# A change to a kernel

A Trainium2 kernel in Tile for eight cores. Each change is traced through the code before it is run; then its result is given, and at the end why.

## The inputs

From the reference program:

~~~python
D_MODEL = 1024
BATCH = 1
SEQ = 512
DEPTH = 2
GRID_W = 64
MEM_LEN = 256
HEAD_DIM = 64
NA_HEADS = 6
NA_WIDTH = NA_HEADS * HEAD_DIM
HY_WIDTH = 256
DIL_HEADS = 6
DIL_WIDTH = DIL_HEADS * HEAD_DIM
MIX_WIDTH = NA_WIDTH + HY_WIDTH + DIL_WIDTH
IN_COLS = 3 * MIX_WIDTH
NA_ROWS = 8
NA_COLS = 16
HY_SHORT = 3
HY_BANDS = 16
HY_EMB = 2 * HY_BANDS + 1
HY_FILTER_W = 64
HY_SHORT_DECAY_PCT = 0.3
HY_LONG_DECAY_PCT = 1.5
HY_TARGET = 1e-2
DIL_CONFIGS = ((128, 1), (512, 4), (2048, 16))
T5_BUCKETS = 32
T5_MAX_DIST = 1024
XA_HEADS = 4
XA_HEAD_DIM = D_MODEL // XA_HEADS
FFN_HIDDEN = 2816
RMS_EPS = 1e-6
NEG_INF = -1e30
FFN1_PRE, FFN1_POST, MIX_PRE, MIX_GROUP, MIX_POST, XA_PRE, XA_MEM, XA_POST, FFN2_PRE, FFN2_POST = range(10)
N_NORMS = 10
kernel_name = "hybrid_natten_hyena_dilated_encoder"
~~~

The reference program's inputs, by name, type and shape, before any split over the cores:

~~~text
x: bfloat16 [1, 512, 1024]
mem: bfloat16 [1, 256, 1024]
norm_g: bfloat16 [2, 10, 1024]
w_in: bfloat16 [2, 1024, 3072]
w_out: bfloat16 [2, 1024, 1024]
na_rpb: bfloat16 [2, 6, 15, 31]
t5_table: bfloat16 [32, 6]
hy_conv_w: bfloat16 [2, 3, 768]
hy_conv_b: bfloat16 [2, 768]
hy_f_w1: bfloat16 [2, 33, 64]
hy_f_b1: bfloat16 [2, 64]
hy_f_w2: bfloat16 [2, 64, 64]
hy_f_b2: bfloat16 [2, 64]
hy_f_w3: bfloat16 [2, 64, 64]
hy_f_b3: bfloat16 [2, 64]
hy_f_w4: bfloat16 [2, 64, 512]
hy_freq: bfloat16 [2, 64]
hy_decay: bfloat16 [2, 512]
hy_skip: bfloat16 [2, 256]
xa_wq: bfloat16 [2, 1024, 1024]
xa_wkv: bfloat16 [2, 1024, 2048]
xa_wo: bfloat16 [2, 1024, 1024]
ffn_w_in: bfloat16 [2, 2, 1024, 5632]
ffn_w_out: bfloat16 [2, 2, 2816, 1024]
~~~

## The kernel

This version passes the check below. Parts that the changes do not touch are left out, as marked.

~~~python
import math
import ml_dtypes
import numpy as np
import concourse.bass as bass
from concourse import mybir
F32 = mybir.dt.float32
BF = mybir.dt.bfloat16
AF = mybir.ActivationFunctionType
ALU = mybir.AluOpType
AX = mybir.AxisListType
GROUPS = [list(range(8))]
ALL = ("core_a", "core_b", "hbm")
NEG = -1e30
EPS = 1e-6
L = 512
def input_shard_spec():
    return {
        "x": (None, ALL, None),
        "ffn_w_out": (None, None, ALL, None),
    }
def _bf(a):
    return np.ascontiguousarray(np.asarray(a, np.float32).astype(ml_dtypes.bfloat16))
def _t5_bucket(rel):
    half, exact = 16, 8
    n = np.abs(rel)
    far = exact + (np.log(np.maximum(n, 1) / exact) / math.log(1024 / exact) * (half - exact)).astype(np.int32)
    far = np.minimum(far, half - 1)
    return (np.where(rel > 0, half, 0) + np.where(n < exact, n, far)).astype(np.int32)
def _constants():
# ... lines 30 to 39 left out
    C, S = np.cos(ang), np.sin(ang)
    def tiles(a):
        return a.reshape(4, 128, 512).transpose(1, 0, 2)
    c["dft"] = _bf(np.concatenate([tiles(C), tiles(S), tiles(C.T), tiles(S.T)], axis=1))
    tl = np.linspace(0.0, 1.0, L, dtype=np.float32)[:, None]
    bands = np.linspace(1e-4, 15, 16, dtype=np.float32)[None, :]
    a = np.float32(2.0 * math.pi / L) * np.arange(L, dtype=np.float32)[:, None] * bands
    z = np.concatenate([tl, np.cos(a), -np.sin(a)], axis=-1).astype(np.float32)
    c["zfeat"] = np.ascontiguousarray(z.T)
    c["tneg"] = np.ascontiguousarray(-tl[:, 0].reshape(4, 128).T)
    r = np.arange(15)[:, None]
    e = np.arange(128)[None, :]
# ... lines 52 to 66 left out
    m = np.concatenate([m[::-1], m[::-1]], axis=0)
    c["namask"] = _bf(np.stack([m if i < 6 else np.zeros_like(m) for i in range(8)]))
    return c
def kernel(tc, ins, outs):
# ... lines 71 to 74 left out
    ENG = mybir.EngineType
# ... lines 76 to 80 left out
    ):
        def ld(o, i):
            return nc.sync.dma_start(out=o, in_=i)
        def ldp(o, i):
            return nc.gpsimd.dma_start(out=o, in_=i)
        def mm(name="mm"):
            return pp.tile([128, 512], F32, name=name, tag="mm", bufs=5)
        def sm(name="sm"):
            return pp.tile([128, 512], F32, name=name, tag="sm", bufs=1)
        def tpt(shape, dt=BF):
            return pp.tile(shape, dt, name="tp", tag="tp", bufs=2)
        xb = [cp.tile([128, 256], BF, name="xb%d" % a) for a in range(2)]
        def load_x(a):
            xsrc = ins["x"][0]
            ld(xb[a][:], bass.AP(tensor=xsrc.tensor, offset=xsrc.offset + a * 32 * 1024, ap=[[256, 4], [1024, 32], [1, 256]]))
        ng = ins["norm_g"]
        gv = {}
        def load_g(l, *ns):
            for n in ns:
                t = sp.tile([128, 256], BF, name="gv", tag="gv", bufs=8)
                src = ng[l, n:n + 1, :]
                ld(t[:], bass.AP(tensor=src.tensor, offset=src.offset, ap=[[256, 4], [0, 32], [1, 256]]))
                gv[l, n] = t
        load_x(0)
        pair = cp.tile([128, 128], F32, name="pair")
# ... lines 106 to 108 left out
        idfl = cp.tile([128, 256], BF, name="idfl")
        ld(idfl[:], cst["idfl"][:, :])
        ident, flip = idfl[:, 0:128], idfl[:, 128:256]
        def load_wi(l, i, gate=False):
            wi = wp.tile([128, 8, 704], BF, name="wi", tag="wi", bufs=2)
            if gate:
                nc.vector.memset(wi[0:1, 0, 0:2], 0.0)
            wsrc = ins["ffn_w_in"][l, i].rearrange("(kt p) c -> p kt c", p=128)
            for part in range(2):
                for gu in range(2):
                    for h in range(2):
                        k0 = h * 4 + part * 2
                        ld(wi[:, k0:k0 + 2, gu * 352:(gu + 1) * 352],
                           wsrc[:, k0:k0 + 2, bass.ds(pid * 352 + gu * 2816, 352)])
            return wi
        def load_wo(l, i):
            wo = wp.tile([128, 3, 1024], BF, name="wo", tag="wo", bufs=2)
            src = ins["ffn_w_out"][l, i]
            for m, R in enumerate((128, 128, 96)):
                for c in range(2):
                    ld(wo[0:R, m, c * 512:(c + 1) * 512], src[m * 128:m * 128 + R, c * 512:(c + 1) * 512])
            return wo
        def load_ffn(l, i, gate=False):
            return load_wi(l, i, gate), load_wo(l, i)
        def load_mix(l):
            wm = wp.tile([128, 8, 480], BF, name="wm", tag="wm", bufs=1)
# ... lines 135 to 145 left out
        def load_sq(late, name, src):
            w = late.tile([128, 8, 1024], BF, name=name, tag=name, bufs=1)
            s = src.rearrange("(kt p) c -> p kt c", p=128)
            for k in range(8):
                for c in range(2):
                    ld(w[:, k, c * 512:(c + 1) * 512], s[:, k, c * 512:(c + 1) * 512])
            return w
        CC = {}
        def send(o, i, **kw):
            s = CC["sems"].pop(0)
            inc = CC["cc"].remote_dma_broadcast_einops(o, i, remote_sem=s, **kw)
            CC["cc"].wait_inc(s, inc, acquire=[o])
        def collective(outs_, n):
            CC["ctx"] = tc.collective(replica_groups=GROUPS, shared_outs=outs_, sems=n)
            CC["cc"] = CC["ctx"].__enter__()
            CC["sems"] = list(CC["cc"].sems)
        def end_collective():
            CC["ctx"].__exit__(None, None, None)
        evs = [[cp.tile([128, 8, 256], BF, name="ev%d%d" % (k, a)) for a in range(2)] for k in range(2)]
        recv = [cp.tile([128, 8, 256], BF, name="recv%d" % a) for a in range(2)]
        yrA = cp.tile([64, 8, 96], BF, name="yrA")
        yrB = cp.tile([64, 8, 64], BF, name="yrB")
        Mx = cp.tile([128, 8, 1024], BF, name="Mx")
        Vx = cp.tile([128, 8, 1024], BF, name="Vx")
        mhalf = cp.tile([128, 3], F32, name="mhalf")
        nc.vector.memset(mhalf[:], -0.5)
        X = [cp.tile([128, 256], F32, name="X%d" % a) for a in range(2)]
        res = [xb[0], xb[1]]
        def rpow(ss, dst_name="r"):
            st = pp.tile([128, 1], F32, name="st", tag="sm", bufs=1)
            nc.tensor.matmul(st[:], lhsT=pair[:], rhs=ss[:], start=True, stop=True)
            e = sp.tile([128, 1], F32, name="e")
            nc.vector.tensor_scalar(out=e[:], in0=st[:], scalar1=EPS, scalar2=None, op0=ALU.add)
            r = sp.tile([128, 1], F32, name="r")
            nc.gpsimd.tensor_tensor(out=r[:], in0=e[:], in1=mhalf[:, 0:1], op=ALU.pow)
            return r
        def post_steps(f, a, l, n, fscale, gscale, dst=None, fine=False):
            ss = sp.tile([128, 1], F32, name="ss")
            junk = sp.tile([128, 256], BF, name="junk")
            nc.scalar.activation(out=junk[:], in_=f[:, 0:256], func=AF.Square, scale=fscale / 32.0, accum_out=ss[:])
            fg = sp.tile([128, 256], F32, name="fg", tag="fg", bufs=2)
            nc.vector.scalar_tensor_tensor(out=fg[:], in0=f[:, 0:256], scalar=gscale, in1=gv[l, n][:], op0=ALU.mult, op1=ALU.mult)
            yield
            r = rpow(ss)
            if fine:
                yield
            d = X[a] if dst is None else dst
            nc.vector.scalar_tensor_tensor(out=d[:], in0=fg[:], scalar=r[:], in1=res[a][:], op0=ALU.mult, op1=ALU.add)
            res[a] = X[a]
        def pre_steps(a, l, n, box, fine=False):
            ss = sp.tile([128, 1], F32, name="ss")
            junk = sp.tile([128, 256], BF, name="junk")
            nc.vector.scalar_tensor_tensor(out=junk[:], in0=res[a][:], scalar=1.0 / 1024, in1=res[a][:], op0=ALU.mult, op1=ALU.mult, accum_out=ss[:])
            xg = sp.tile([128, 256], F32, name="xg", tag="fg", bufs=2)
            nc.vector.tensor_tensor(out=xg[:], in0=res[a][:], in1=gv[l, n][:], op=ALU.mult)
            yield
            r = rpow(ss)
            if fine:
                yield
            u = sp.tile([128, 256], BF, name="u", tag="u", bufs=2)
            nc.vector.tensor_scalar(out=u[:], in0=xg[:], scalar1=r[:], scalar2=None, op0=ALU.mult)
            yield
            box.append(transpose2(u, nc.vector.tensor_copy))
        def transpose2(u, copy):
            tp = tpt([128, 2, 128])
            for j in range(2):
                nc.tensor.transpose(tp[:, j, :], u[:, j * 128:(j + 1) * 128], ident)
            uT = sp.tile([128, 2, 128], BF, name="uT", tag="uT", bufs=3)
            copy(out=uT[:], in_=tp[:])
            return uT
        def pre_gather(a, l, n, ev, fine=False):
            box = []
            yield from pre_steps(a, l, n, box, fine)
            send(ev[a][:], box[0][:].rearrange("p a b -> p (a b)"), repeat="R p f -> S p R f")
        def evt(e, j, q):
            return e[:, :, j * 128 + q * 32:j * 128 + q * 32 + 32]
        def run(gen):
            for _ in gen or ():
                pass
        def merge(bulk, chain, at):
            for n, _ in enumerate(bulk):
                for _ in range(at.count(n)):
                    next(chain, None)
            run(chain)
        def both(*a, **k):
            run(both_steps(*a, **k))
        def both_steps(g0, g1, lag=0, rest_later=False):
            gens = [g0, g1]
            live = [True, True]
            for _ in range(lag):
                live[0] = live[0] and next(g0, "end") != "end"
                yield
            while live[0]:
                for k in range(2):
                    if live[k]:
                        live[k] = next(gens[k], "end") != "end"
                        yield
            if not rest_later:
                yield from g1
        ROWS = (128, 128, 96)
        def ffn_bulk(a, ev, wts, recv, hooks={}):
            def hook(k):
                for f in hooks.get((a, k), ()):
                    f()
            wi, wo = wts
            hT = sp.tile([128, 3, 2, 8, 16], BF, name="hT", tag="hT", bufs=2)
            for m in range(3):
                R = ROWS[m]
                acc = mm("acc")
                for gu in range(2):
                    c0 = gu * 352 + m * 128
                    n = 0
                    for j in range(2):
                        for q in range(4):
                            nc.tensor.matmul(acc[0:R, gu * 256:gu * 256 + 256], lhsT=wi[:, q * 2 + j, c0:c0 + R],
                                             rhs=evt(ev[a], j, q), start=(n == 0), stop=(n == 7))
                            n += 1
                    yield
                    if gu == 1:
                        th = sp.tile([128, 256], F32, name="th")
                        nc.scalar.activation(out=th[0:R, :], in_=acc[0:R, 0:256], func=AF.Tanh, scale=0.5)
                        aa = sp.tile([128, 256], F32, name="a")
                        nc.vector.scalar_tensor_tensor(out=aa[0:R, :], in0=th[0:R, :], scalar=1.0, in1=acc[0:R, 0:256], op0=ALU.add, op1=ALU.mult)
                        nc.vector.tensor_tensor(
                            out=hT[0:R, m].rearrange("p t s i -> p s t i"),
                            in0=aa[0:R, :].rearrange("p (s t i) -> p s t i", s=8, t=2),
                            in1=acc[0:R, 256:512].rearrange("p (s t i) -> p s t i", s=8, t=2), op=ALU.mult)
                    hook("g%d" % (m * 2 + gu))
                    if gu == 1:
                        yield
            part = sp.tile([128, 8, 256], BF, name="part%d" % a, tag="part%d" % a, bufs=1)
            pv = part[:].rearrange("p (q t) d -> p q t d", t=2)
            os = []
            def out_mm(n, ms):
                dh, tt = n // 2, n % 2
                for m in ms:
                    R = ROWS[m]
                    nc.tensor.matmul(os[n][:], lhsT=hT[0:R, m, tt].rearrange("p s i -> p (s i)"),
                                     rhs=wo[0:R, m, dh * 512:(dh + 1) * 512], start=(m == 0), stop=(m == 2))
            for n in range(3):
                os.append(mm("o"))
                out_mm(n, (0, 1))
            yield
            for n in range(4):
                dh, tt = n // 2, n % 2
                if n == 3:
                    os.append(mm("o"))
                out_mm(n, (2,) if n < 3 else (0, 1, 2))
                dst = pv[:, 2 * dh:2 * dh + 2, tt, :]
                ov = os[n][:].rearrange("p (q d) -> p q d", q=2)
                if tt == 0:
                    nc.scalar.copy(out=dst, in_=ov)
                else:
                    nc.vector.tensor_copy(out=dst, in_=ov)
                hook("o%d" % n)
                if tt == 1:
                    send(recv[a][dh * 64:(dh + 1) * 64], part[:, 4 * dh:4 * dh + 4, :], rearrange="R (S i) m d -> S (m i) R d")
                yield
            hook("end")
        def ffn_sum(a, l, npost, recv, dst=None):
            f = mm("f")
            for r8 in range(8):
                nc.tensor.matmul(f[:, 0:256], lhsT=ident, rhs=recv[a][:, r8, :], start=(r8 == 0), stop=(r8 == 7))
            yield from post_steps(f, a, l, npost, 0.5, 0.25, dst, fine=True)
        def ffn_chain(a, l, npost, recv, nl, npre, ev):
            yield from ffn_sum(a, l, npost, recv)
            yield from pre_gather(a, nl, npre, ev, fine=True)
        WA, WB = [], []
        msk = cp.tile([128, 64], BF, name="msk")
        P = {}
        def bias_loads(pr):
            na = pr.tile([90, 2, 128], BF, name="na_tab", bufs=1)
# ... lines 318 to 320 left out
            t5 = pr.tile([34, 6], BF, name="t5", bufs=1)
            nc.gpsimd.memset(t5[:], 1.0)
            ld(t5[0:32, :], ins["t5_table"][:, :])
            oh = pr.tile([34, 1920], BF, name="oh", tag="oh", bufs=1)
            ld(oh[:], cst["onehot"][:, :])
            ld(msk[:], cst["namask"][bass.ds(pid, 1)].rearrange("o p c -> (o p) c"))
            T = [nc.dram_tensor("bias_tab%d" % l, [12, 15, 128], BF) for l in range(2)]
            P.update(t5=t5, oh=oh, T=T, na=na, dt=pr.tile([6, 1920], BF, name="dil_tab", tag="dt", bufs=1))
        def bias_tab(q):
            o = sm("tab")
            nc.tensor.matmul(o[0:6, 0:480], lhsT=P["t5"][:], rhs=P["oh"][:, q * 480:(q + 1) * 480], start=True, stop=True)
            nc.vector.tensor_copy(out=P["dt"][:, q * 480:(q + 1) * 480], in_=o[0:6, 0:480])
        def bias_write():
            for l in range(2):
                ld(P["T"][l][0:6].rearrange("h r c -> (h r) c"), P["na"][:, l, :])
                ld(P["T"][l][6:12].rearrange("h r c -> h (r c)"), P["dt"][:])
        def bias_read():
            T = P["T"]
            for l in range(2):
                wa = cp.tile([128, 14, 64], BF, name="WA%d" % l)
# ... lines 341 to 344 left out
            wb = cp.tile([128, 10, 64], BF, name="WB")
# ... lines 346 to 350 left out
        BT = {}
        def bias_flip(l):
            t = WA[l]
            for c in range(2):
                o = pp.tile([128, 512], F32, name="flip", tag="tp", bufs=2)
                ov = o[:, 0:448].rearrange("p (a b) -> p a b", a=7)
                nc.tensor.matmul(ov, lhsT=flip, rhs=WA[l][:, c * 7:c * 7 + 7, :], start=True, stop=False)
                nc.tensor.matmul(ov, lhsT=flip, rhs=msk[:].unsqueeze(1).broadcast_to([128, 7, 64]), start=False, stop=True)
                nc.scalar.mul(out=t[:, c * 7:c * 7 + 7, :], in_=ov, mul=-1.0)
            BT["A", l] = t
        def bias_flip_b():
            t = WB[0]
            for c in range(2):
                o = pp.tile([128, 512], F32, name="flip", tag="tp", bufs=2)
                ov = o[:, 0:320].rearrange("p (a b) -> p a b", a=5)
                nc.tensor.matmul(ov, lhsT=flip, rhs=WB[0][:, c * 5:c * 5 + 5, :], start=True, stop=True)
                nc.scalar.mul(out=t[:, c * 5:c * 5 + 5, :], in_=ov, mul=-1.0)
            BT["B"] = t
        dft = cp.tile([128, 16, 512], BF, name="dft")
        cw = cp.tile([96, 2, 4], F32, name="cw")
        G1 = [cp.tile([128, 2, 4, 32], F32, name="G1_%d" % l) for l in range(2)]
        G2 = [cp.tile([128, 2, 4, 32], F32, name="G2_%d" % l) for l in range(2)]
        def dft_loads():
            for q in range(16):
                ld(dft[:, q, :], cst["dft"][:, q, :])
        def hy_loads(pr):
            zf = pr.tile([33, 512], F32, name="zf", bufs=1)
            ld(zf[:], cst["zfeat"][:, :])
            w1b = pr.tile([33, 2, 64], BF, name="w1b", bufs=1)
            ld(w1b[:], ins["hy_f_w1"].rearrange("l k n -> k l n"))
            bfv = pr.tile([128, 4], BF, name="bfv", bufs=1)
            for q, nm in enumerate(("hy_f_b1", "hy_f_b2", "hy_f_b3", "hy_freq")):
                ld(bfv[:, q:q + 1], ins[nm].rearrange("l (n o) -> (l n) o", o=1))
            P.update(h=zf, bfv=bfv, w1b=w1b)
        def hy_casts1(pr):
            fb = pr.tile([128, 4], F32, name="fb", bufs=1)
            nc.gpsimd.tensor_copy(out=fb[:], in_=P["bfv"][:])
            w1 = pr.tile([33, 128], F32, name="w1", bufs=1)
            nc.gpsimd.tensor_copy(out=w1[:], in_=P["w1b"][:].rearrange("k l n -> k (l n)"))
            P.update(fb=fb, w=[w1])
        def hy_loads2(pr):
            for nm in ("hy_f_w2", "hy_f_w3"):
                b = pr.tile([128, 128], BF, name=nm + "b", bufs=1)
# ... lines 394 to 397 left out
            w4b = pr.tile([128, 2, 2, 32], BF, name="w4b", bufs=1)
# ... lines 399 to 401 left out
            tneg = pr.tile([128, 4], F32, name="tneg", bufs=1)
            ldp(tneg[:], cst["tneg"][:, :])
            decb = pr.tile([128, 2, 2, 32], BF, name="decb", bufs=1)
            skb = pr.tile([128, 2, 32], BF, name="skb", bufs=1)
# ... lines 406 to 409 left out
            cwb = pr.tile([96, 2, 3], BF, name="cwb", bufs=1)
            cbb = pr.tile([96, 2], BF, name="cbb", bufs=1)
# ... lines 412 to 417 left out
        def hy_casts(pr):
            for nm in ("hy_f_w2", "hy_f_w3"):
                f = pr.tile([128, 128], F32, name=nm + "f", bufs=1)
                nc.gpsimd.tensor_copy(out=f[:], in_=P[nm][:])
                P["w"].append(f)
            w4 = pr.tile([128, 128], F32, name="w4", bufs=1)
            nc.gpsimd.tensor_copy(out=w4[:], in_=P["w4b"][:].rearrange("k a b c -> k (a b c)"))
            nc.gpsimd.tensor_copy(out=cw[:, :, 0:3], in_=P["cwb"][:])
            nc.gpsimd.tensor_copy(out=cw[:, :, 3:4], in_=P["cbb"][:].unsqueeze(2))
            sk = pr.tile([128, 2, 32], F32, name="sk", bufs=1)
            nc.gpsimd.tensor_scalar(out=sk[:], in0=P["skb"][:], scalar1=1.0 / 512, scalar2=None, op0=ALU.mult)
            P.update(w4=w4, sk=sk)
        def hy_decay(pr):
            absd = pr.tile([128, 128], F32, name="absd", bufs=1)
            dv = P["decb"][:].rearrange("p a b c -> p (a b c)")
            nc.vector.scalar_tensor_tensor(out=absd[:], in0=dv, scalar=-1.0, in1=dv, op0=ALU.mult, op1=ALU.max)
            E = pr.tile([128, 4, 128], F32, name="hyE", bufs=1)
            for tt in range(4):
                nc.scalar.activation(out=E[:, tt, :], in_=absd[:], func=AF.Exp, scale=P["tneg"][:, tt:tt + 1])
            P.update(E=E)
        def hy_mlp_a(pr, q):
            o = sm("mlp")
            nc.tensor.matmul(o[:], lhsT=P["w"][q][:], rhs=P["h"][:], start=True, stop=True)
            y = pr.tile([128, 512], F32, name="mlpy", tag="oh", bufs=1)
            nc.vector.tensor_scalar(out=y[:], in0=o[:], scalar1=P["fb"][:, q:q + 1], scalar2=P["fb"][:, 3:4], op0=ALU.add, op1=ALU.mult)
            k = pr.tile([128, 512], F32, name="mlpk", bufs=1)
            nc.vector.tensor_scalar(out=k[:], in0=y[:], scalar1=1.0 / (2 * math.pi), scalar2=12582912.0, op0=ALU.mult, op1=ALU.add)
            nc.vector.tensor_scalar(out=k[:], in0=k[:], scalar1=12582912.0, scalar2=None, op0=ALU.subtract)
            nc.vector.scalar_tensor_tensor(out=y[:], in0=k[:], scalar=-2 * math.pi, in1=y[:], op0=ALU.mult, op1=ALU.add)
            yc = pr.tile([128, 512], F32, name="mlpc", tag="hyhd", bufs=1)
            nc.vector.tensor_scalar(out=yc[:], in0=y[:], scalar1=math.pi, scalar2=-math.pi, op0=ALU.min, op1=ALU.max)
            P["y"] = yc
        def hy_mlp_b(pr):
            h = pr.tile([128, 512], F32, name="mlph", bufs=1)
            nc.scalar.activation(out=h[:], in_=P["y"][:], func=AF.Sin)
            P["h"] = h
        def hy_w4(pr):
            hd = pr.tile([128, 4, 2, 2, 32], F32, name="hyhd", tag="hyhd", bufs=1)
            hs = pr.tile([128, 2, 4, 64], BF, name="hyhs", bufs=1)
            o = mm("h4")
            for tt in range(4):
                nc.tensor.matmul(o[:, tt * 128:(tt + 1) * 128], lhsT=P["h"][:, tt * 128:(tt + 1) * 128], rhs=P["w4"][:], start=True, stop=True)
            nc.vector.tensor_tensor(out=hd[:].rearrange("p t a b c -> p (t a b c)"), in0=o[:], in1=P["E"][:].rearrange("p t c -> p (t c)"), op=ALU.mult)
            nc.vector.memset(hd[0:1, 0, :, 1, :], 0.0)
# ... lines 462 to 466 left out
        def hy_F():
            hs, sk = P["hs"], P["sk"]
            F = mm("Frs")
# ... lines 470 to 475 left out
            for l in range(2):
                fr = Fv[:, 0, :, l, :]
                fs = Fv[:, 1, :, l, :]
                for q in range(2):
                    nc.vector.scalar_tensor_tensor(out=G1[l][:, q], in0=fr, scalar=1.0 / 512, in1=sk[:, l, :].unsqueeze(1).broadcast_to([128, 4, 32]),
                                                   op0=ALU.mult, op1=ALU.add)
                    nc.scalar.mul(out=G2[l][:, q], in_=fs, mul=(-1.0 if q == 0 else 1.0) / 512)
        def mem_loads(pr):
            mb = pr.tile([128, 1024], BF, name="memb", bufs=1)
            src = ins["mem"][0]
            for c in range(2):
                ld(mb[:, c * 512:(c + 1) * 512], src[bass.ds((pid % 2) * 128, 128), c * 512:(c + 1) * 512])
            gm = []
            for l in range(2):
                g = pr.tile([128, 8], BF, name="gm%d" % l, bufs=1)
                ld(g[:], ng[l, 6].rearrange("(k p) -> p k", p=128))
                gm.append(g)
            P.update(mb=mb, gm=gm)
        def mem_norm(pr):
            mb = P["mb"]
            ms = pr.tile([128, 1], F32, name="memss", bufs=1)
            mn = pr.tile([128, 1024], BF, name="memn", tag="memn", bufs=1)
            nc.scalar.activation(out=mn[:], in_=mb[:], func=AF.Square, scale=1.0 / 32, accum_out=ms[:])
            nc.vector.tensor_scalar(out=ms[:], in0=ms[:], scalar1=EPS, scalar2=None, op0=ALU.add)
            mr = pr.tile([128, 1], F32, name="memr", bufs=1)
            nc.gpsimd.tensor_tensor(out=mr[:], in0=ms[:], in1=mhalf[:, 0:1], op=ALU.pow)
            nc.vector.tensor_scalar(out=mn[:], in0=mb[:], scalar1=mr[:], scalar2=None, op0=ALU.mult)
            P["mn"] = mn
            P["mT"] = pr.tile([128, 8, 128], BF, name="memT", bufs=1)
        def mem_T(k):
            tp = pp.tile([128, 4, 128], BF, name="memtp", tag="tp", bufs=2)
            for kk in range(4):
                nc.tensor.transpose(tp[:, kk, :], P["mn"][:, (k + kk) * 128:(k + kk + 1) * 128], ident)
            nc.vector.tensor_copy(out=P["mT"][:, k:k + 4, :], in_=tp[:])
        mg1 = cp.tile([128, 8, 128], BF, name="memg1")
        def mem_g(pr, l):
            mg = pr.tile([128, 8, 128], BF, name="memg0", tag="memn", bufs=1) if l == 0 else mg1
            nc.gpsimd.tensor_tensor(out=mg[:], in0=P["mT"][:], in1=P["gm"][l][:].unsqueeze(2).broadcast_to([128, 8, 128]), op=ALU.mult)
            P["mg%d" % l] = mg
        def xa_tiles():
            k0 = wp.tile([128, 8, 704], BF, name="kt0", tag="wi", bufs=2)[:].rearrange("p a b -> p (a b)")
            k1 = wp.tile([128, 3, 1024], BF, name="kt1", tag="wo", bufs=2)[:].rearrange("p a b -> p (a b)")
            v = lambda t: t.rearrange("p (k c) -> p k c", k=8)
            return dict(wk=v(k0[:, 0:2048]), wv=v(k0[:, 2048:4096]), wq=v(k1[:, 0:2048]), qt=[v(k0[:, 4096:5120]), v(k1[:, 2048:3072])])
        def xa_loads(l, V):
            for nm, src, off in (("wq", ins["xa_wq"], 0), ("wk", ins["xa_wkv"], 0), ("wv", ins["xa_wkv"], 1024)):
                w = src[l].rearrange("(kt p) c -> p kt c", p=128)
                for k in range(0, 8, 2):
                    ld(V[nm][:, k:k + 2, :], w[:, k:k + 2, bass.ds((pid // 2) * 256 + off, 256)])
        def xa_wo_load(l, late, V):
            w = late.tile([128, 2, 1024], BF, name="wov", tag="wov", bufs=1)
            for c in range(2):
                for h in range(2):
                    ld(w[:, c, h * 512:(h + 1) * 512], ins["xa_wo"][l][bass.ds((pid // 2) * 256 + c * 128, 128), h * 512:(h + 1) * 512])
            V["wo"] = w
        def xa_q(V):
            for c in range(2):
                tp = pp.tile([128, 8, 128], BF, name="qtp", tag="tp", bufs=2)
                for k in range(8):
                    nc.tensor.transpose(tp[:, k, :], V["wq"][:, k, c * 128:(c + 1) * 128], ident)
                (nc.scalar.copy if c == 0 else nc.vector.tensor_copy)(out=V["qt"][c], in_=tp[:])
                yield
        def xa_k(l, V):
            o = mm("kps")
            for w in range(2):
                for c in range(2):
                    for k in range(8):
                        nc.tensor.matmul(o[:, (w * 2 + c) * 128:(w * 2 + c + 1) * 128], lhsT=V["wv" if w else "wk"][:, k, c * 128:(c + 1) * 128],
                                         rhs=P["mg%d" % l][:, k, :], start=(k == 0), stop=(k == 7))
            kT = sp.tile([128, 2, 128], BF, name="xkT", bufs=1)
            nc.scalar.mul(out=kT[:], in_=o[:, 0:256].rearrange("p (c m) -> p c m", c=2), mul=1.0 / 16)
            vT = sp.tile([128, 2, 128], BF, name="xvT", bufs=1)
            nc.vector.tensor_copy(out=vT[:], in_=o[:, 256:512].rearrange("p (c m) -> p c m", c=2))
            V.update(kT=kT, vT=vT)
        def xa_m(V):
            V["M"] = sp.tile([128, 8, 256], BF, name="xM", tag="part0", bufs=1)[:].rearrange("p a b -> p (a b)")[:, 0:1024]
            for h in range(2):
                o = mm("mps")
                for k in range(4):
                    for c in range(2):
                        nc.tensor.matmul(o[:, k * 128:(k + 1) * 128], lhsT=V["qt"][c][:, h * 4 + k, :], rhs=V["kT"][:, c, :], start=(c == 0), stop=(c == 1))
                (nc.scalar.copy if h == 0 else nc.vector.tensor_copy)(out=V["M"][:, h * 512:(h + 1) * 512], in_=o[:])
        def xa_v(V):
            V["V"] = sp.tile([128, 8, 256], BF, name="xV", tag="part1", bufs=1)[:].rearrange("p a b -> p (a b)")[:, 0:1024]
            for h in range(2):
                o = mm("vps")
                for c in range(2):
                    nc.tensor.matmul(o[:], lhsT=V["vT"][:, c, :], rhs=V["wo"][:, c, h * 512:(h + 1) * 512], start=(c == 0), stop=(c == 1))
                (nc.scalar.copy if h == 0 else nc.vector.tensor_copy)(out=V["V"][:, h * 512:(h + 1) * 512], in_=o[:])
        def xa_send(V):
            send(Mx[:], V["M"], repeat="R p f -> S p R f")
            send(Vx[:], V["V"], repeat="R p f -> S p R f")
        def mix_tiles():
            t = {}
            for nm in ("kp", "qp", "vp", "hp"):
                t[nm] = mm(nm)
            return t
        def proj(a, ev, wm, T):
            for nm, c0, w in (("kp", 128, 128), ("qp", 0, 128), ("hp", 256, 96), ("vp", 352, 128)):
                n = 0
                dst = T[nm][0:w, :].rearrange("p (s a t) -> p s a t", s=8, a=2)[:, :, a, :]
                for j in range(2):
                    for q in range(4):
                        nc.tensor.matmul(dst, lhsT=wm[:, q * 2 + j, c0:c0 + w], rhs=evt(ev[a], j, q), start=(n == 0), stop=(n == 7))
                        n += 1
                yield
        def mix_core(l, T, hooks, yrA, yrB):
            def hook(k):
                for f in hooks.get(k, ()):
                    f()
            kp, qp, hp, vp = T["kp"], T["qp"], T["hp"], T["vp"]
            ysA = sp.tile([64, 8, 96], BF, name="ysA", bufs=1)
            ysB = sp.tile([64, 8, 64], BF, name="ysB", bufs=1)
            nc.gpsimd.memset(ysB[:], 0.0)
            va = sp.tile([128, 4, 2, 65], BF, name="va", bufs=1)
            nc.gpsimd.memset(va[:, :, :, 64:65], 1.0)
            kT = sp.tile([128, 512], BF, name="kT", bufs=1)
            qT = sp.tile([128, 512], BF, name="qT", bufs=1)
            vT = sp.tile([128, 512], BF, name="vT", tag="vx", bufs=1)
# ... lines 595 to 597 left out
            uc = sp.tile([128, 512], F32, name="uc", tag="uc", bufs=1)[0:96]
            H = {}
            def hy0():
                nc.vector.tensor_scalar(out=uc, in0=hp[0:96, :], scalar1=cw[:, l, 1:2], scalar2=cw[:, l, 3:4], op0=ALU.mult, op1=ALU.add)
                nc.vector.scalar_tensor_tensor(out=uc[:, 1:512], in0=hp[0:96, 0:511], scalar=cw[:, l, 0:1], in1=uc[:, 1:512], op0=ALU.mult, op1=ALU.add)
            def hy1():
                nc.vector.scalar_tensor_tensor(out=uc[:, 0:511], in0=hp[0:96, 1:512], scalar=cw[:, l, 2:3], in1=uc[:, 0:511], op0=ALU.mult, op1=ALU.add)
                z = sp.tile([64, 512], BF, name="z", bufs=1)
                nc.scalar.copy(out=z[32:64, :], in_=uc[64:96, :])
                nc.vector.tensor_tensor(out=z[0:32, :], in0=uc[32:64, :], in1=uc[0:32, :], op=ALU.mult)
                H["z"] = z
            def hy2():
                tz = pp.tile([128, 4, 64], BF, name="tz", tag="sm", bufs=1)
                for tt in range(4):
                    nc.tensor.transpose(tz[:, tt, :], H["z"][:, tt * 128:(tt + 1) * 128], ident[0:64, 0:64])
                zT = sp.tile([128, 4, 64], BF, name="zT", bufs=1)
                nc.vector.tensor_copy(out=zT[:], in_=tz[:])
                H["zT"] = zT
            def hy3():
                Z = pp.tile([128, 2, 4, 32], F32, name="Z", tag="sm", bufs=1)
# ... lines 618 to 621 left out
                T1 = sp.tile([128, 2, 4, 32], F32, name="T1", tag="th")
                T2 = sp.tile([128, 2, 4, 32], F32, name="T2", tag="a")
# ... lines 624 to 626 left out
                Y = sp.tile([128, 2, 4, 32], BF, name="Y", bufs=1)
                nc.vector.tensor_tensor(out=Y[:], in0=T1[:], in1=T2[:], op=ALU.add)
                H["Y"] = Y
            def hy4():
                yp = pp.tile([128, 4, 32], F32, name="yp", tag="sm", bufs=1)
                for tt in range(4):
                    for n in range(8):
                        nc.tensor.matmul(yp[:, tt, :], lhsT=dft[:, 8 + n, tt * 128:(tt + 1) * 128], rhs=H["Y"][:, n // 4, n % 4, :], start=(n == 0), stop=(n == 7))
                yv = ysA[:].rearrange("p (t h) c -> p t h c", h=2)
                for h in range(2):
                    b = h * 64
                    nc.vector.tensor_tensor(out=yv[:, :, h, 64:96], in0=yp[b:b + 64], in1=H["zT"][b:b + 64, :, 32:64], op=ALU.mult)
            U = {}
            def att_s(un):
                hd, qi = (0, un) if un < 4 else (1, un - 4)
                b = hd * 64
                S = mm("S")
                Wt = BT["A", l] if hd == 0 else BT["B"]
                w0 = (384 - 128 * qi) if hd == 0 else 128 * (1 - qi)
                nc.tensor.matmul(S[:], lhsT=qT[b:b + 64, qi * 128:(qi + 1) * 128], rhs=kT[b:b + 64, :], start=True, stop=True)
                nm = sp.tile([128, 1], F32, name="nm", bufs=3)
                nc.vector.tensor_tensor_reduce(out=S[:], in0=S[:], in1=Wt[:].rearrange("p a b -> p (a b)")[:, w0:w0 + 512], scale=1.0, scalar=3e38,
                                               op0=ALU.add, op1=ALU.min, accum_out=nm[:])
                Pb = sp.tile([128, 512], BF, name="P", tag="P", bufs=3)
                nc.scalar.activation(out=Pb[:], in_=S[:], func=AF.Exp, bias=nm[:], scale=-1.0)
                U[un] = Pb
            def att_t(un):
                tp = tpt([128, 4, 128])
                for kt in range(4):
                    nc.tensor.transpose(tp[:, kt, :], U[un][:, kt * 128:(kt + 1) * 128], ident)
                PT = sp.tile([128, 4, 128], BF, name="PT", tag="PT", bufs=2)
                if un % 2 == 0:
                    nc.scalar.copy(out=PT[:], in_=tp[:])
                else:
                    nc.vector.tensor_copy(out=PT[:], in_=tp[:])
                U[un] = PT
            def att_v(un):
                hd = 0 if un < 4 else 1
                if un % 2 == 0:
                    U["ot"] = mm("ot")
# ... lines 667 to 670 left out
                if un % 2 == 1:
                    rc = sp.tile([64, 4], F32, name="rc")
                    nc.vector.reciprocal(out=rc[:], in_=ov[:, :, 64])
                    s0 = (un // 2) * 4
                    dst = ysA[:, s0:s0 + 4, 0:64] if hd == 0 else ysB[:, bass.ds((pid % 2) * 4, 4), :]
                    nc.vector.tensor_tensor(out=dst, in0=ov[:, :, 0:64], in1=rc[:].unsqueeze(2).broadcast_to([64, 4, 64]), op=ALU.mult)
            def vprep():
                nc.scalar.copy(out=vT[:], in_=vp[:])
                tv = tpt([128, 4, 128])
                for kt in range(4):
                    nc.tensor.transpose(tv[:, kt, :], vT[:, kt * 128:(kt + 1) * 128], ident)
                nc.scalar.copy(out=va[:, :, :, 0:64], in_=tv[:].rearrange("p t (h c) -> p t h c", h=2))
# ... lines 683 to 714 left out
            hook("a2a")
        def group_norm(yrA, yrB, gg):
            s4 = sp.tile([64, 4], F32, name="s4")
            a384 = 1.0 / math.sqrt(384.0)
            srcs = [(yrA[:, 0:6, 0:64], a384), (yrA[:, :, 64:96], 1.0 / 16), (yrA[:, 6:8, 0:64], a384), (yrB[:], a384)]
            for q, (s, sc) in enumerate(srcs):
                junk = sp.tile([128, 512], BF, name="junkg", bufs=1)[0:64].rearrange("p (a b) -> p a b", a=8)
                jv = junk[:, 0:s.shape[1], 0:s.shape[2]]
                if q in (0, 3):
                    nc.scalar.activation(out=jv, in_=s, func=AF.Square, scale=sc, accum_out=s4[:, q:q + 1])
                else:
                    nc.vector.scalar_tensor_tensor(out=jv, in0=s, scalar=sc * sc, in1=s, op0=ALU.mult, op1=ALU.mult, accum_out=s4[:, q:q + 1])
            nc.vector.tensor_tensor(out=s4[:, 2:3], in0=s4[:, 2:3], in1=s4[:, 3:4], op=ALU.add)
            s3 = sp.tile([64, 3], F32, name="s3")
            nc.vector.tensor_scalar(out=s3[:], in0=s4[:, 0:3], scalar1=EPS, scalar2=None, op0=ALU.add)
            r3 = sp.tile([64, 3], F32, name="r3")
            nc.gpsimd.tensor_tensor(out=r3[:], in0=s3[:], in1=mhalf[0:64, :], op=ALU.pow)
            yn = sp.tile([64, 16, 64], BF, name="yn", tag="uc", bufs=1)
            nc.vector.tensor_scalar(out=yn[:, 0:6, :], in0=yrA[:, 0:6, 0:64], scalar1=r3[:, 0:1], scalar2=None, op0=ALU.mult)
            nc.scalar.activation(out=yn[:, 6:10, :].rearrange("p a b -> p (a b)").rearrange("p (r c) -> p r c", r=8), in_=yrA[:, :, 64:96], func=AF.Copy, scale=r3[:, 1:2])
            nc.vector.tensor_scalar(out=yn[:, 10:12, :], in0=yrA[:, 6:8, 0:64], scalar1=r3[:, 2:3], scalar2=None, op0=ALU.mult)
            ysel = yrB[:].rearrange("p (j e) f -> p j e f", e=2)[:, :, bass.ds(pid // 4, 1), :]
            nc.vector.tensor_scalar(out=yn[:, 12:16, :].unsqueeze(2), in0=ysel, scalar1=r3[:, 2:3], scalar2=None, op0=ALU.mult)
            tp = tpt([128, 8, 64])
            for k in range(8):
                nc.tensor.transpose(tp[:, k, :], yn[:, 2 * k:2 * k + 2, :].rearrange("p a b -> p (a b)"), ident[0:64, 0:64])
            yT = sp.tile([128, 8, 64], BF, name="yT", bufs=1)
            nc.vector.tensor_tensor(out=yT[:], in0=tp[:], in1=gg[:].unsqueeze(2).broadcast_to([128, 8, 64]), op=ALU.mult)
            return yT
        def sq_mm(lhs, rhs):
            f = mm("f")
            for k in range(8):
                for q in range(4):
                    nc.tensor.matmul(f[q * 32:(q + 1) * 32, 0:256], lhsT=lhs(k), rhs=rhs(k, q), start=(k == 0), stop=(k == 7),
                                     tile_position=(0, q * 32))
            return f
        def rows_lhs(uT):
            return lambda k: uT[:, k % 2, (k // 2) * 32:(k // 2) * 32 + 32]
        def tail(a, l, yT, wout, ev):
            f = sq_mm(lambda k: yT[:, k, a * 32:(a + 1) * 32], lambda k, q: wout[:, k, q * 256:(q + 1) * 256])
            yield from post_steps(f, a, l, 4, 1.0, 1.0)
            box = []
            yield from pre_steps(a, l, 5, box)
            yield
            S = sq_mm(rows_lhs(box[0]), lambda k, q: Mx[:, 2 * q:2 * q + 2, k * 128:(k + 1) * 128])
            nm = sp.tile([128, 1], F32, name="xnm")
            nc.vector.tensor_reduce(out=nm[:], in_=S[:, 0:256], axis=AX.X, op=ALU.max, negate=True)
            Pb = sp.tile([128, 256], BF, name="xP", tag="xr", bufs=2)
            den = sp.tile([128, 1], F32, name="xden")
            nc.scalar.activation(out=Pb[:], in_=S[:, 0:256], func=AF.Exp, bias=nm[:], accum_out=den[:])
            yield
            rd = sp.tile([128, 1], F32, name="xrd")
            nc.vector.reciprocal(out=rd[:], in_=den[:])
            Pn = sp.tile([128, 256], BF, name="xPn", tag="xr", bufs=2)
            nc.vector.tensor_scalar(out=Pn[:], in0=Pb[:], scalar1=rd[:], scalar2=None, op0=ALU.mult)
            yield
            PT = transpose2(Pn, nc.vector.tensor_copy)
            yield
            f = sq_mm(rows_lhs(PT), lambda k, q: Vx[:, k, q * 256:(q + 1) * 256])
            yield from post_steps(f, a, l, 7, 1.0, 1.0, fine=(a == 1))
            yield from pre_gather(a, l, 8, ev, fine=(a == 1))
        def load_gg(l):
            b = cp.tile([128, 8], BF, name="gg%d" % l)
            ld(b[:], ng[l, 3].rearrange("(k p) -> p k", p=128))
            return b
        MANUAL = {ENG.PE, ENG.DVE, ENG.Activation}
        def manual(more=set()):
            m = tc.manual_schedule(engines=MANUAL | more)
            m.__enter__()
            return m
        ms = manual({ENG.Pool})
        wi = load_wi(0, 0)
        prep_ctx = tc.sbuf_pool(name="prep", bufs=1)
        pr = prep_ctx.__enter__()
        wo = load_wo(0, 0)
        bias_loads(pr)
        hy_loads(pr)
        mem_loads(pr)
        load_g(0, 1, 2)
        W = {}
        gg = [load_gg(0), load_gg(1)]
        XV = [xa_tiles()]
        def loads_b():
            bias_write()
            W["wm"] = load_mix(0)
            bias_read()
            xa_loads(0, XV[0])
            dft_loads()
            load_g(0, 4, 5)
            W["f2"] = load_ffn(0, 1)
        F0 = {
            (0, "g3"): [lambda: hy_casts1(pr)],
            (0, "g4"): [lambda: bias_tab(0)],
            (0, "g5"): [lambda: bias_tab(1)],
            (0, "o1"): [lambda: bias_tab(2)],
            (0, "o2"): [lambda: bias_tab(3), loads_b],
            (0, "end"): [lambda: hy_mlp_a(pr, 0)],
            (1, "g3"): [lambda: hy_casts(pr)],
            (1, "g5"): [lambda: hy_decay(pr), lambda: hy_mlp_b(pr)],
            (1, "end"): [lambda: hy_mlp_a(pr, 1), lambda: hy_mlp_b(pr), lambda: mem_norm(pr)],
        }
        late_ctx = tc.sbuf_pool(name="late", bufs=1, reuse_waits="tile")
        def open_late():
            prep_ctx.__exit__(None, None, None)
            W["late"] = late_ctx.__enter__()
            W["wout"] = load_sq(W["late"], "wout", ins["w_out"][0])
            xa_wo_load(0, W["late"], XV[0])
            load_g(0, 7, 8)
        M0 = {
            "u0": [lambda: hy_w4(pr), hy_F],
            "u2": [lambda: xa_k(0, XV[0])],
            "u3": [open_late],
            "pv": [lambda: xa_m(XV[0]), lambda: xa_v(XV[0])],
            "a2a": [lambda: xa_send(XV[0])],
        }
        FF = [3, 4, 6, 7, 9, 10]
        FB = [0, 1, 3, 4, 6, 7]
        def ffn_out(a):
            ob = sp.tile([128, 256], BF, name="ob", tag="u", bufs=2)
            yield from ffn_sum(a, 1, 9, recv, ob)
            send(evs[0][a][:], ob[:], repeat="R p f -> S p R f")
            dst = out[0].rearrange("(r a t) d -> a t r d", r=8, a=2)[a]
            for q in range(4):
                nc.sync.dma_start(out=dst[:, :, q * 256:(q + 1) * 256], in_=evs[0][a][q * 32:(q + 1) * 32])
        def proj_q(a, ev, wm, T, V):
            yield from proj(a, ev, wm, T)
            yield from xa_q(V)
        def mix_all(l, ev, hooks):
            nonlocal ms
            T = mix_tiles()
            heat(8 if l == 1 else 5)
            merge(proj_q(0, ev, W["wm"], T, XV[l]), CH[1], [0, 1, 2, 3])
            for f in hooks.get("pre", ()):
                f()
            if l == 1:
                W["f2"] = load_ffn(1, 1, gate=True)
                load_g(1, 4, 5, 7)
                xa_k(1, XV[1])
                heat(4)
            run(proj(1, ev, W["wm"], T))
            ms.__exit__(None, None, None)
            def again():
                nonlocal ms
                ms = manual({ENG.Pool})
            mix_core(l, T, dict(hooks, manual=[again]), yrA, yrB)
            return group_norm(yrA, yrB, gg[l])
        def heat(n):
            wt = mm("wt")
            for _ in range(2 * n):
                nc.tensor.matmul(wt[:, 0:256], lhsT=xb[0][:, 0:128], rhs=xb[0][:], start=True, stop=True)
        CH = {}
        shared = [t[:] for t in evs[0] + evs[1] + recv + [yrA, yrB, Mx, Vx]]
        collective(shared, 38)
        def warm(n):
            wt = mm("wt")
            for _ in range(n):
                nc.tensor.matmul(wt[:, 0:256], lhsT=xb[0][:, 0:128], rhs=xb[0][:], start=True, stop=True)
                yield
        def start():
            yield from both_steps(pre_gather(0, 0, 0, evs[0]), pre_gather(1, 0, 0, evs[0]), lag=1)
        wg = warm(30)
        for _ in range(3):
            next(wg)
        for _ in start():
            for _ in range(3):
                next(wg, None)
        run(wg)
        hy_loads2(pr)
        run(ffn_bulk(0, evs[0], (wi, wo), recv, F0))
        merge(ffn_bulk(1, evs[0], (wi, wo), recv, F0), ffn_chain(0, 0, 1, recv, 0, 2, evs[1]), FF)
        CH[1] = ffn_chain(1, 0, 1, recv, 0, 2, evs[1])
        def exp_table():
            t = sp.tile([128, 1], F32, name="et")
            nc.scalar.activation(out=t[:], in_=mhalf[:, 0:1], func=AF.Exp)
        M0["pre"] = [lambda: mem_T(0), lambda: mem_T(4), lambda: mem_g(pr, 0), lambda: mem_g(pr, 1),
                     lambda: hy_mlp_a(pr, 2), lambda: bias_flip(0), bias_flip_b, lambda: hy_mlp_b(pr), exp_table]
        yT = mix_all(0, evs[1], M0)
        late = W["late"]
        W["wm"] = load_mix(1)
        load_g(0, 9)
        f10 = load_ffn(1, 0)
        tl = [tail(a, 0, yT, W["wout"], evs[0]) for a in range(2)]
        both(tl[0], tl[1], lag=2, rest_later=True)
        bias_flip(1)
        load_g(1, 0, 1, 2)
        W["wout"] = load_sq(late, "wout", ins["w_out"][1])
        heat(3)
        merge(ffn_bulk(0, evs[0], W["f2"], recv), tl[1], [0, 1, 3, 4])
        XV.append(xa_tiles())
        merge(ffn_bulk(1, evs[0], W["f2"], recv), ffn_chain(0, 0, 9, recv, 1, 0, evs[1]), FF)
        xa_loads(1, XV[1])
        xa_wo_load(1, late, XV[1])
        heat(3)
        merge(ffn_bulk(0, evs[1], f10, recv), ffn_chain(1, 0, 9, recv, 1, 0, evs[1]), FB)
        merge(ffn_bulk(1, evs[1], f10, recv), ffn_chain(0, 1, 1, recv, 1, 2, evs[0]), FF)
        CH[1] = ffn_chain(1, 1, 1, recv, 1, 2, evs[0])
        M1 = {"pv": [lambda: xa_m(XV[1]), lambda: xa_v(XV[1])], "a2a": [lambda: xa_send(XV[1])]}
        yT = mix_all(1, evs[0], M1)
        load_g(1, 8, 9)
        tl = [tail(a, 1, yT, W["wout"], evs[1]) for a in range(2)]
        both(tl[0], tl[1], lag=2, rest_later=True)
        heat(5)
        merge(ffn_bulk(0, evs[1], W["f2"], recv), tl[1], [0, 1, 3, 4])
        merge(ffn_bulk(1, evs[1], W["f2"], recv), ffn_out(0), [3, 4, 6])
        heat(6)
        run(ffn_out(1))
        end_collective()
        ms.__exit__(None, None, None)
        late_ctx.__exit__(None, None, None)
~~~

## The check

Each version is built for the chip and then run in the instruction-level simulator with its race detector on. The run must end, and the outputs must be finite and agree with the reference within bounds. A version can fail by a data race, a semaphore race, a deadlock, NaN or inf, wrong values, a read of memory that it has not written, or a refusal by the build. The simulator fills memory that was never written with NaN and refuses most reads of bytes that still belong to an earlier tile. Tile gives a tile its slot at its first write; tiles of one tag take their slots in the order in which the code first writes them, while other ready work may be reordered; a deadlock over slots is found when the kernel is built.

## Change 1, to the kernel above

~~~diff
--- before.py
+++ after.py
@@ -185,10 +185,10 @@
             nc.scalar.activation(out=junk[:], in_=f[:, 0:256], func=AF.Square, scale=fscale / 32.0, accum_out=ss[:])
             fg = sp.tile([128, 256], F32, name="fg", tag="fg", bufs=2)
             nc.vector.scalar_tensor_tensor(out=fg[:], in0=f[:, 0:256], scalar=gscale, in1=gv[l, n][:], op0=ALU.mult, op1=ALU.mult)
-            yield
+            yield 2.5
             r = rpow(ss)
             if fine:
-                yield
+                yield 1.2
             d = X[a] if dst is None else dst
             nc.vector.scalar_tensor_tensor(out=d[:], in0=fg[:], scalar=r[:], in1=res[a][:], op0=ALU.mult, op1=ALU.add)
             res[a] = X[a]
@@ -198,13 +198,13 @@
             nc.vector.scalar_tensor_tensor(out=junk[:], in0=res[a][:], scalar=1.0 / 1024, in1=res[a][:], op0=ALU.mult, op1=ALU.mult, accum_out=ss[:])
             xg = sp.tile([128, 256], F32, name="xg", tag="fg", bufs=2)
             nc.vector.tensor_tensor(out=xg[:], in0=res[a][:], in1=gv[l, n][:], op=ALU.mult)
-            yield
+            yield 1.2
             r = rpow(ss)
             if fine:
-                yield
+                yield 1.2
             u = sp.tile([128, 256], BF, name="u", tag="u", bufs=2)
             nc.vector.tensor_scalar(out=u[:], in0=xg[:], scalar1=r[:], scalar2=None, op0=ALU.mult)
-            yield
+            yield 0.45
             box.append(transpose2(u, nc.vector.tensor_copy))
         def transpose2(u, copy):
             tp = tpt([128, 2, 128])
@@ -242,6 +242,15 @@
                         yield
             if not rest_later:
                 yield from g1
+        def timed(g0, g1, lag):
+            left = [[0.0, 0, g0], [lag, 1, g1]]
+            while left:
+                q = min(left, key=lambda e: e[:2])
+                dt = next(q[2], None)
+                if dt is None:
+                    left.remove(q)
+                else:
+                    q[0] += dt
         ROWS = (128, 128, 96)
         def ffn_bulk(a, ev, wts, recv, hooks={}):
             def hook(k):
@@ -752,27 +761,27 @@
             return lambda k: uT[:, k % 2, (k // 2) * 32:(k // 2) * 32 + 32]
         def tail(a, l, yT, wout, ev):
             f = sq_mm(lambda k: yT[:, k, a * 32:(a + 1) * 32], lambda k, q: wout[:, k, q * 256:(q + 1) * 256])
-            yield from post_steps(f, a, l, 4, 1.0, 1.0)
+            yield from post_steps(f, a, l, 4, 1.0, 1.0, fine=True)
             box = []
-            yield from pre_steps(a, l, 5, box)
-            yield
+            yield from pre_steps(a, l, 5, box, fine=True)
+            yield 0.65
             S = sq_mm(rows_lhs(box[0]), lambda k, q: Mx[:, 2 * q:2 * q + 2, k * 128:(k + 1) * 128])
             nm = sp.tile([128, 1], F32, name="xnm")
             nc.vector.tensor_reduce(out=nm[:], in_=S[:, 0:256], axis=AX.X, op=ALU.max, negate=True)
             Pb = sp.tile([128, 256], BF, name="xP", tag="xr", bufs=2)
             den = sp.tile([128, 1], F32, name="xden")
             nc.scalar.activation(out=Pb[:], in_=S[:, 0:256], func=AF.Exp, bias=nm[:], accum_out=den[:])
-            yield
+            yield 2.9
             rd = sp.tile([128, 1], F32, name="xrd")
             nc.vector.reciprocal(out=rd[:], in_=den[:])
             Pn = sp.tile([128, 256], BF, name="xPn", tag="xr", bufs=2)
             nc.vector.tensor_scalar(out=Pn[:], in0=Pb[:], scalar1=rd[:], scalar2=None, op0=ALU.mult)
-            yield
+            yield 0.35
             PT = transpose2(Pn, nc.vector.tensor_copy)
-            yield
+            yield 0.65
             f = sq_mm(rows_lhs(PT), lambda k, q: Vx[:, k, q * 256:(q + 1) * 256])
-            yield from post_steps(f, a, l, 7, 1.0, 1.0, fine=(a == 1))
-            yield from pre_gather(a, l, 8, ev, fine=(a == 1))
+            yield from post_steps(f, a, l, 7, 1.0, 1.0, fine=True)
+            yield from pre_gather(a, l, 8, ev, fine=True)
         def load_gg(l):
             b = cp.tile([128, 8], BF, name="gg%d" % l)
             ld(b[:], ng[l, 3].rearrange("(k p) -> p k", p=128))
@@ -894,12 +903,12 @@
         load_g(0, 9)
         f10 = load_ffn(1, 0)
         tl = [tail(a, 0, yT, W["wout"], evs[0]) for a in range(2)]
-        both(tl[0], tl[1], lag=2, rest_later=True)
+        timed(tl[0], tl[1], 2.75)
         bias_flip(1)
         load_g(1, 0, 1, 2)
         W["wout"] = load_sq(late, "wout", ins["w_out"][1])
         heat(3)
-        merge(ffn_bulk(0, evs[0], W["f2"], recv), tl[1], [0, 1, 3, 4])
+        run(ffn_bulk(0, evs[0], W["f2"], recv))
         XV.append(xa_tiles())
         merge(ffn_bulk(1, evs[0], W["f2"], recv), ffn_chain(0, 0, 9, recv, 1, 0, evs[1]), FF)
         xa_loads(1, XV[1])
@@ -912,9 +921,9 @@
         yT = mix_all(1, evs[0], M1)
         load_g(1, 8, 9)
         tl = [tail(a, 1, yT, W["wout"], evs[1]) for a in range(2)]
-        both(tl[0], tl[1], lag=2, rest_later=True)
+        timed(tl[0], tl[1], 2.75)
         heat(5)
-        merge(ffn_bulk(0, evs[1], W["f2"], recv), tl[1], [0, 1, 3, 4])
+        run(ffn_bulk(0, evs[1], W["f2"], recv))
         merge(ffn_bulk(1, evs[1], W["f2"], recv), ffn_out(0), [3, 4, 6])
         heat(6)
         run(ffn_out(1))
~~~

### Trace

1. The diff, hunk by hunk.
- `post_steps`: the two yields now carry 2.5 and 1.2. Tiles around them: `ss`, `junk`, `fg` (tag "fg", bufs=2), `st` (PSUM tag "sm", bufs=1).
- `pre_steps`: the yields carry 1.2, 1.2 (fine) and 0.45. Tiles: `xg` (tag "fg"), `u` (tag "u", bufs=2).
- New `timed(g0, g1, lag)`: a Python-time merge of two generators by accumulated time.
- `tail`: both `post_steps`, `pre_steps` and `pre_gather` now run fine; the other yields carry 0.65, 2.9, 0.35, 0.65. Tiles: `Pb` and `Pn` (tag "xr", bufs=2), `uT`/`PT` (tag "uT", bufs=3), "tp" (bufs=2), "mm" (bufs=5).
- Layer 0 driver: `timed(tl[0], tl[1], 2.75)` replaces `both(..., lag=2, rest_later=True)`, and the following `merge(ffn_bulk(0...), tl[1], ...)` becomes `run(ffn_bulk(0...))`.
- Layer 1 driver: the same two replacements.

2. Do the new yield values disturb the other consumers? `merge` calls `next(chain, None)` and discards the value; `run` ignores values; `both_steps` compares with "end", and a float differs from it. `start` iterates `both_steps`, which yields its own None. Closed.

3. Does `timed` drop a generator early? It removes an entry on `dt is None`, so a bare `yield` on the tail path would end that tail. The path is `post_steps`, `pre_steps`, `tail`, `pre_gather`; every yield in them carries a number, and `pre_gather` has only `yield from pre_steps`. `key=lambda e: e[:2]` compares time and index, never generators. Closed.

4. The segments of one tail, with their start times for a=0:
- s1 at 0: `sq_mm`, Square, `fg`; +2.5.
- s2 at 2.5: `rpow`; +1.2.
- s3 at 3.7: `X[a]` from `fg`, then `ss`, `xg`; +1.2.
- s4 at 4.9: `rpow`; +1.2.
- s5 at 6.1: `u`; +0.45.
- s6 at 6.55: transpose into `uT`; +0.65.
- s7 at 7.2: scores S, `nm`, `Pb`, `den`; +2.9.
- s8 at 10.1: `rd`, `Pn` from `Pb`; +0.35.
- s9 at 10.45: `PT` from `Pn`; +0.65.
- s10 at 11.1: third `sq_mm`, Square, `fg`; +2.5.
- s11 13.6, s12 14.8, s13 16.0, s14 17.2, s15 17.65 (`send`).
For a=1 each time is 2.75 later: s1 2.75, s2 5.25, s3 6.45, s4 7.65, s5 8.85, s6 9.3, s7 9.95, s8 12.85, s9 13.2, s10 13.85, s11 16.35, s12 17.55, s13 18.75, s14 19.95, s15 20.4.

5. The merged order, writing A for a=0 and B for a=1: A1 A2 B1 A3 A4 B2 A5 B3 A6 A7 B4 B5 B6 B7 A8 A9 A10 B8 B9 A11 B10 A12 A13 B11 A14 B12 A15 B13 B14 B15. The near pair that matters is B7 at 9.95 against A8 at 10.1. The 0.15 gap is far above float rounding.

6. Tag "fg", two slots: does a third tile ever become live? A1 writes fg1, B1 writes fg2. A3 reads fg1 into `X[0]` before it writes xg3, so fg1's readers are all ahead of that write on VectorE. B3 likewise frees fg2 before xg4, after A5 has already read xg3. A10 and B10 each find a slot free (B5 read xg4), and A12, B12 each read the old tile before writing the new one. At most two are live. Closed.

7. Tags "u", "uT" and "tp". `u` lives A5 to A6 and B5 to B6, which are disjoint. `uT` lives A6 to A7 and B6 to B7, then `PT` A9 to A10 and B9 to B10; three slots suffice. Each "tp" tile is drained by the copy within its own segment. Closed.

8. Tags "mm" and "sm". Each `f` or S is read only inside the segment that writes it, by Square/`fg` or by `nm`/`Pb`. `st` is read by the `e` instruction directly after its matmul. Nothing is held across a yield. Closed.

9. Tag "xr", two slots. The lines are `Pb = sp.tile([128, 256], BF, name="xP", tag="xr", bufs=2)`, written by the Exp activation in s7, and `Pn = sp.tile([128, 256], BF, name="xPn", tag="xr", bufs=2)`, written by `nc.vector.tensor_scalar(out=Pn[:], in0=Pb[:], ...)` in s8.
By the merged order, the first writes of this tag are:
- A7: Pb of a=0 takes the first slot.
- B7: Pb of a=1 takes the second slot.
- A8: Pn of a=0 needs a third.
Question: can one of the two be released before A8? Pb of a=0 has one reader, the `tensor_scalar` of A8 itself, the very instruction that needs the slot. Pb of a=1 has one reader, the `tensor_scalar` of B8, later in the code.

10. Can B8 run ahead of A8 to open a slot? B8 writes Pn of a=1, another "xr" tile, which also needs a slot, and tiles of one tag are first written in code order, so A8 comes first. VectorE is also in `MANUAL`; whether `again` has re-entered manual mode by this point depends on `mix_core`, partly left out, but the tag order gives the same result either way. B8's own operand Pb of a=1 would likewise be held by B8 itself. A8 waits for a release that depends on A8 or on B8, and B8 stands behind A8: a cycle.

11. Was this reached before the change? With `both(..., lag=2)`, the old segments were o1 (f, fg), o2 (r, X, xg), o3 (r, u), o4 (uT), o5 (Pb), o6 (Pn), o7 (PT). The order ran A1 A2 A3 B1 A4 B2 A5 B3 A6 B4 A7 B5. A's `Pb` and `Pn` were both finished with by A7, before B5 wrote the second `Pb`. Only two "xr" tiles were live at once, which fits bufs=2. The new lag of 2.75 is shorter than the 2.9 assigned to the Exp stage, so B's `Pb` now enters between A's `Pb` and `Pn`.

12. Remaining places. The sends: A15 pops its semaphore before B15, the number of sends is unchanged, and both complete in code before `run(ffn_bulk(0, ...))`, so the read of `evs[0][0]` follows its send. `load_g(1, 0, 1, 2)` now follows all tail reads of `gv`, which is no stricter on the slots. Layer 1 repeats the same "xr" order. No other fault appears.

13. Weighing: the only fault is in step 9, certain on every schedule because the third "xr" tile needs a slot that its own instruction or a later one must free. It is met at scheduling, in layer 0's tail, before any simulation. The forecast is a slot deadlock found at the build.

Verdict before the run: it deadlocks (chance of passing: 3 in 100).

### Result

The version deadlocked.

~~~text
concourse.bass_interp.DeadlockException: Deadlock detected!
Tile kt1_1791 (needed by I-1925, InstDMACopy from kernel.py::83) is waiting for a slot of tag 'wo' of pool 'wts' (bufs=2); all of that tag's slots are held by wo_1303, wo_468.
Tile gv_2350 (needed by I-2351, InstDMACopy from kernel.py::83) is waiting for a slot of tag 'gv' (without tag= or offset=, a tile's tag is its name) of pool 'work' (bufs=8); all of that tag's slots are held by gv_1141, gv_1143, gv_1292, gv_1668, gv_1670, gv_1672, gv_2346, gv_2348.
Tile xPn_1514 (needed by I-1515, InstTensorScalarPtr from kernel.py::778) is waiting for a slot of tag 'xr' of pool 'work' (bufs=2); all of that tag's slots are held by xP_1458, xP_1509.
If the tiles on a line above must be live at the same time, raise bufs= for their tag or give some of them another tag.
Core 0, ins I-1517, InstMatmult from kernel.py::212 deadlocked waiting for instruction I-1515, InstTensorScalarPtr from kernel.py::778 to complete in instruction I-1517
Core 0, ins I-1518, InstMatmult from kernel.py::212 deadlocked waiting for instruction I-1515, InstTensorScalarPtr from kernel.py::778 to complete in instruction I-1518
Core 0, ins I-1518, InstMatmult from kernel.py::212 deadlocked waiting for instruction I-1517, InstMatmult from kernel.py::212 to start in instruction I-1518
Core 0, ins I-1520, InstTensorCopy from kernel.py::214 deadlocked waiting for instruction I-1518, InstMatmult from kernel.py::212 to complete in instruction I-1520
Core 0, ins I-1520, InstTensorCopy from kernel.py::214 deadlocked waiting for instruction I-1517, InstMatmult from kernel.py::212 to complete in instruction I-1520
Core 0, ins I-1520, InstTensorCopy from kernel.py::214 deadlocked waiting for instruction I-1515, InstTensorScalarPtr from kernel.py::778 to start in instruction I-1520
Core 0, ins I-1522, InstMatmult from kernel.py::757 deadlocked waiting for instruction I-1520, InstTensorCopy from kernel.py::214 to complete in instruction I-1522
[cut]
~~~

## Trying a fix

Step 9 found it, and step 10 closed the cycle: `xPn_1514` waits for tag 'xr', bufs=2, held by `xP_1458` (core half 0) and `xP_1509` (half 1). The 'wo' and 'gv' waits come from tiles queued behind this stall. Normalising `Pb` in place removes the third tile at no cost in space.

~~~diff
--- before.py
+++ after.py
@@ -775,8 +775,7 @@
             rd = sp.tile([128, 1], F32, name="xrd")
             nc.vector.reciprocal(out=rd[:], in_=den[:])
-            Pn = sp.tile([128, 256], BF, name="xPn", tag="xr", bufs=2)
-            nc.vector.tensor_scalar(out=Pn[:], in0=Pb[:], scalar1=rd[:], scalar2=None, op0=ALU.mult)
+            nc.vector.tensor_scalar(out=Pb[:], in0=Pb[:], scalar1=rd[:], scalar2=None, op0=ALU.mult)
             yield 0.35
-            PT = transpose2(Pn, nc.vector.tensor_copy)
+            PT = transpose2(Pb, nc.vector.tensor_copy)
             yield 0.65
             f = sq_mm(rows_lhs(PT), lambda k, q: Vx[:, k, q * 256:(q + 1) * 256])
~~~

Each tail now has one "xr" tile, live from its Exp to its transpose, so the two halves fill two slots exactly and no write needs a third. The product overwrites the same elements it reads, as `k` does in `hy_mlp_a`, and keeps the same bfloat16 rounding. No space is added. The remaining risk is another slot or order fault behind this one in the interleaved tails; the counts of "fg", "u" and "uT" hold, so passing is likely. Chance of passing: 90 in 100.

The patched version passed the check.

The run met no other fault behind the slot cycle; the patched version was not run on a chip. The patch cures the fault and keeps the new interleaving and all of the change. It gives up only the unnormalised `Pb`, which nothing else reads. Raising `bufs` to 3 on both "xr" lines would likely also do. "(core half 0)" is `a=0`, one half of this core's rows.

## Why change 1 failed

The case is decided by the stated rule that a tile takes its slot at its first write: an instruction that writes a new tile of a tag while it is the last reader of an old one cannot free that slot for itself. Before the change `both(..., lag=2, rest_later=True)` protected these lines, because the a=0 tail had read its `Pn` before a=1 wrote its `Pb`.

On a chip. The build stops while the instructions are being ordered, so no program exists and nothing reaches a chip.

The trace in hindsight. The cause was reached rightly. Step 9 decided it, at "A8: Pn of a=0 needs a third". Recounting step 5 gives the same order, with B7 at 9.95 before A8 at 10.1, and step 11's old order, in which A7 precedes B5, also holds.

Step 10 noted that `mix_core` is partly left out, but rested its finding on the tag's order, so nothing was guessed. The pass of the patched version shows that steps 6 to 8 and 12 hid no second failure under this check. The trace did not forecast the waits on 'wo' and 'gv'. They were gone once the "xr" cycle was, which bears out that they lay downstream of it.

To carry over. When two copies of a generator are interleaved in a new order, list the first writes and last reads of each shared tag in the merged order. An instruction that writes a new tile of a tag while reading an old one needs a free slot beside every tile still held.
